# Retention over the prompt rewritten from one 512-token decay product to four 128-token chunks with a carried state

A Trainium2 kernel in raw Bass, reviewed for correctness before it was run.

## The reference

~~~python
import math
import jax, jax.numpy as jnp
from jax import lax
import numpy as np
D_MODEL = 2048
BATCH = 1
SEQ = 512
DEPTH = 1
DEC_BATCH = 8
DEC_SEQ = 1
PAST_LEN = 512
PAGE_SIZE = 128
ATTN_HEADS = 8
ATTN_HEAD_DIM = 128
IDX_HEADS = 16
IDX_HEAD_DIM = 64
TOPK_MAX = 256
Q_BLOCK = 128
RET_HEADS = 8
RET_DK = 128
RET_DV = 128
RET_CHUNK = 128
ROPE_BASE = 10000.0
D_FF = 4 * D_MODEL
EPS = 1e-6
MIX_WIDTH = ATTN_HEADS * ATTN_HEAD_DIM + RET_HEADS * RET_DV
PROJ_SPLITS = (ATTN_HEADS * ATTN_HEAD_DIM, ATTN_HEAD_DIM, ATTN_HEAD_DIM,
               IDX_HEADS * IDX_HEAD_DIM, IDX_HEAD_DIM, IDX_HEADS,
               RET_HEADS * RET_DK, RET_HEADS * RET_DK, RET_HEADS * RET_DV, RET_HEADS * RET_DV)
PROJ_WIDTH = sum(PROJ_SPLITS)
kernel_name = 'dsa_retention_parallel_hybrid_step'
def rmsnorm(x, g):
    xf = x.astype(jnp.float32)
    y = xf * lax.rsqrt(jnp.mean(jnp.square(xf), -1, keepdims=True) + EPS)
    return (y * g.astype(jnp.float32)).astype(x.dtype)
def layernorm(x, g, b):
    xf = x.astype(jnp.float32)
    mu = jnp.mean(xf, -1, keepdims=True)
    var = jnp.mean(jnp.square(xf - mu), -1, keepdims=True)
    y = (xf - mu) * lax.rsqrt(var + EPS) * g.astype(jnp.float32) + b.astype(jnp.float32)
    return y.astype(x.dtype)
def rotary(x, pos):
    half = x.shape[-1] // 2
    inv = ROPE_BASE ** (-jnp.arange(half, dtype=jnp.float32) / half)
    ang = pos[:, None] * inv[None, :]
    cos = jnp.cos(ang)[None, :, None, :]
    sin = jnp.sin(ang)[None, :, None, :]
    xf = x.astype(jnp.float32)
    x1, x2 = xf[..., :half], xf[..., half:]
    return jnp.concatenate([x1 * cos - x2 * sin, x2 * cos + x1 * sin], -1).astype(x.dtype)
def ret_log_gamma():
    return jnp.log1p(-jnp.exp2(-5.0 - jnp.arange(RET_HEADS, dtype=jnp.float32)))
def mixer_inputs(x, pos0, norm1_g, w_in, idx_k_norm_g, idx_k_norm_b):
    b, n, _ = x.shape
    h = rmsnorm(x, norm1_g)
    proj = h @ w_in
    cuts = np.cumsum(PROJ_SPLITS)[:-1].tolist()
    qa, ka, va, qi, ki, wi, qr, kr, vr, gr = jnp.split(proj, cuts, axis=-1)
    qa = qa.reshape(b, n, ATTN_HEADS, ATTN_HEAD_DIM)
    qi = qi.reshape(b, n, IDX_HEADS, IDX_HEAD_DIM)
    ki = layernorm(ki, idx_k_norm_g, idx_k_norm_b)
    wi = wi * (IDX_HEADS ** -0.5)
    pos = jnp.arange(n, dtype=jnp.float32) + pos0
    qr = rotary(qr.reshape(b, n, RET_HEADS, RET_DK), pos)
    kr = rotary(kr.reshape(b, n, RET_HEADS, RET_DK), pos) * (RET_DK ** -0.5)
    vr = vr.reshape(b, n, RET_HEADS, RET_DV)
    return qa, ka, va, qi, ki, wi, qr, kr, vr, gr
def dsa_attend(q, qi, wi, k, v, ki, q_pos0):
    b, nq = q.shape[:2]
    L = k.shape[1]
    k_sel = min(TOPK_MAX, L // 4)
    qb = Q_BLOCK if nq % Q_BLOCK == 0 else nq
    nb = nq // qb
    kpos = jnp.arange(L, dtype=jnp.int32)
    qpos = (jnp.arange(nq, dtype=jnp.int32) + q_pos0).reshape(nb, qb)
    kif = ki.astype(jnp.float32)
    def to_blocks(a):
        return a.reshape((b, nb, qb) + a.shape[2:]).swapaxes(0, 1)
    def block(args):
        qq, qqi, ww, pp = args
        s = jnp.einsum('bqhd,bkd->bqhk', qqi.astype(jnp.float32), kif)
        score = jnp.einsum('bqhk,bqh->bqk', jax.nn.relu(s), ww.astype(jnp.float32)) * (IDX_HEAD_DIM ** -0.5)
        causal = kpos[None, None, :] <= pp[None, :, None]
        score = jnp.where(causal, score, -jnp.inf)
        _, idx = lax.top_k(score, k_sel)
        kg = jax.vmap(lambda kk, ii: kk[ii])(k, idx)
        vg = jax.vmap(lambda vv, ii: vv[ii])(v, idx)
        valid = idx <= pp[None, :, None]
        sc = jnp.einsum('bqhd,bqkd->bqhk', qq, kg).astype(jnp.float32) * (ATTN_HEAD_DIM ** -0.5)
        sc = jnp.where(valid[:, :, None, :], sc, -jnp.inf)
        p = jax.nn.softmax(sc, axis=-1)
        return jnp.einsum('bqhk,bqkd->bqhd', p.astype(vg.dtype), vg)
    out = lax.map(block, (to_blocks(q), to_blocks(qi), to_blocks(wi), qpos))
    return out.swapaxes(0, 1).reshape(b, nq, ATTN_HEADS * ATTN_HEAD_DIM)
def ret_chunk(R, q, k, v, lg):
    q = q.astype(jnp.float32)
    k = k.astype(jnp.float32)
    v = v.astype(jnp.float32)
    n = q.shape[1]
    i = jnp.arange(n, dtype=jnp.float32)
    diff = i[:, None] - i[None, :]
    decay = jnp.where(diff[None] >= 0, jnp.exp(jnp.maximum(diff, 0.0)[None] * lg[:, None, None]), 0.0)
    inner = jnp.einsum('bhij,bjhe->bihe', jnp.einsum('bihd,bjhd->bhij', q, k) * decay[None], v)
    cross = jnp.einsum('bihd,bhde->bihe', q, R) * jnp.exp((i + 1.0)[:, None] * lg[None, :])[None, :, :, None]
    zeta = jnp.exp((n - 1.0 - i)[:, None] * lg[None, :])
    R_new = jnp.exp(n * lg)[None, :, None, None] * R + jnp.einsum('bjhd,bjhe,jh->bhde', k, v, zeta)
    return R_new, inner + cross
def retention_prompt(q, k, v):
    b, n = q.shape[:2]
    c = RET_CHUNK if n % RET_CHUNK == 0 else n
    nc = n // c
    lg = ret_log_gamma()
    def chunks(a):
        return a.reshape((b, nc, c) + a.shape[2:]).swapaxes(0, 1)
    R0 = jnp.zeros((b, RET_HEADS, RET_DK, RET_DV), jnp.float32)
    R, out = lax.scan(lambda R, xs: ret_chunk(R, xs[0], xs[1], xs[2], lg), R0, (chunks(q), chunks(k), chunks(v)))
    return out.swapaxes(0, 1).reshape(b, n, RET_HEADS, RET_DV), R
def finish(x, attn_o, ret_o, gr, w_out, norm2_g, w_up, w_down, final_norm_g):
    b, n, _ = x.shape
    rn = ret_o * lax.rsqrt(jnp.mean(jnp.square(ret_o), -1, keepdims=True) + EPS)
    rg = rn.reshape(b, n, RET_HEADS * RET_DV) * jax.nn.silu(gr.astype(jnp.float32))
    mixed = jnp.concatenate([attn_o.astype(x.dtype), rg.astype(x.dtype)], -1) @ w_out
    x = x + mixed
    u = rmsnorm(x, norm2_g) @ w_up
    x = x + jnp.square(jax.nn.relu(u)) @ w_down
    return rmsnorm(x, final_norm_g)
def gather_pages(cache, page_table):
    return cache[page_table].reshape(page_table.shape[0], -1, cache.shape[-1])
def setup_inputs(seed: int = 0) -> dict:
    key = jax.random.key(seed)
    ks = jax.random.split(key, 17)
    n_pages = PAST_LEN // PAGE_SIZE
    used = DEC_BATCH * n_pages
    n_pool = used + max(1, used // 4)
    f32 = jnp.float32
    gamma = 1.0 - jnp.exp2(-5.0 - jnp.arange(RET_HEADS, dtype=f32))
    ret_std = jnp.sqrt(1.0 / (1.0 - gamma ** 2)) * (RET_DK ** -0.5)
    page_table = jax.random.permutation(ks[6], n_pool)[:used].reshape(DEC_BATCH, n_pages).astype(jnp.int32)
    return {
        'x_prompt': jax.random.normal(ks[0], (BATCH, SEQ, D_MODEL), f32),
        'x_sample': jax.random.normal(ks[1], (DEC_BATCH, DEC_SEQ, D_MODEL), f32),
        'cache_k': jax.random.normal(ks[2], (n_pool, PAGE_SIZE, ATTN_HEAD_DIM), f32),
        'cache_v': jax.random.normal(ks[3], (n_pool, PAGE_SIZE, ATTN_HEAD_DIM), f32),
        'cache_idx_k': jax.random.normal(ks[4], (n_pool, PAGE_SIZE, IDX_HEAD_DIM), f32),
        'state_ret': jax.random.normal(ks[5], (DEC_BATCH, RET_HEADS, RET_DK, RET_DV), f32) * ret_std[None, :, None, None],
        'page_table': page_table,
        'norm1_g': 1.0 + 0.02 * jax.random.normal(ks[7], (D_MODEL,), f32),
        'w_in': jax.random.normal(ks[8], (D_MODEL, PROJ_WIDTH), f32) * (D_MODEL ** -0.5),
        'idx_k_norm_g': 1.0 + 0.02 * jax.random.normal(ks[9], (IDX_HEAD_DIM,), f32),
        'idx_k_norm_b': 0.02 * jax.random.normal(ks[10], (IDX_HEAD_DIM,), f32),
        'w_out': jax.random.normal(ks[11], (MIX_WIDTH, D_MODEL), f32) * (MIX_WIDTH ** -0.5),
        'norm2_g': 1.0 + 0.02 * jax.random.normal(ks[12], (D_MODEL,), f32),
        'w_up': jax.random.normal(ks[13], (D_MODEL, D_FF), f32) * (D_MODEL ** -0.5),
        'w_down': jax.random.normal(ks[14], (D_FF, D_MODEL), f32) * (D_FF ** -0.5),
        'final_norm_g': 1.0 + 0.02 * jax.random.normal(ks[15], (D_MODEL,), f32),
    }
def reference(x_prompt, x_sample, cache_k, cache_v, cache_idx_k, state_ret, page_table,
              norm1_g, w_in, idx_k_norm_g, idx_k_norm_b, w_out, norm2_g, w_up, w_down, final_norm_g):
    past_len = page_table.shape[1] * cache_k.shape[1]
    y_prompt = x_prompt
    y_sample = x_sample
    for _layer in range(DEPTH):
        qa, ka, va, qi, ki, wi, qr, kr, vr, gr = mixer_inputs(
            y_prompt, 0, norm1_g, w_in, idx_k_norm_g, idx_k_norm_b)
        attn_p = dsa_attend(qa, qi, wi, ka, va, ki, 0)
        ret_p, ret_state_p = retention_prompt(qr, kr, vr)
        y_prompt = finish(y_prompt, attn_p, ret_p, gr, w_out, norm2_g, w_up, w_down, final_norm_g)
        sqa, ska, sva, sqi, ski, swi, sqr, skr, svr, sgr = mixer_inputs(
            y_sample, past_len, norm1_g, w_in, idx_k_norm_g, idx_k_norm_b)
        k_all = jnp.concatenate([gather_pages(cache_k, page_table), ska.astype(cache_k.dtype)], 1)
        v_all = jnp.concatenate([gather_pages(cache_v, page_table), sva.astype(cache_v.dtype)], 1)
        ik_all = jnp.concatenate([gather_pages(cache_idx_k, page_table), ski.astype(cache_idx_k.dtype)], 1)
        attn_s = dsa_attend(sqa, sqi, swi, k_all, v_all, ik_all, past_len)
        ret_state_s, ret_s = ret_chunk(state_ret.astype(jnp.float32), sqr, skr, svr, ret_log_gamma())
        y_sample = finish(y_sample, attn_s, ret_s, sgr, w_out, norm2_g, w_up, w_down, final_norm_g)
    return (y_prompt, y_sample, ka, va, ki, ret_state_p, ska, sva, ski, ret_state_s)
_drawn_inputs = setup_inputs
def setup_inputs(seed=0):
    import zlib
    import numpy as np
    out = dict(_drawn_inputs(seed))
    spreads = {}
    factors = {'norm2_g': 3.364, 'final_norm_g': 2.733}
    for name, (base, spread) in spreads.items():
        noise = np.random.default_rng([zlib.crc32(name.encode()), seed]).standard_normal(out[name].shape)
        drawn = base * np.exp(spread * noise) if base else spread * noise
        out[name] = __import__('jax').numpy.asarray(drawn.astype(out[name].dtype))
    for name, factor in factors.items():
        out[name] = (out[name] * factor).astype(out[name].dtype)
    return out
~~~

## The kernel before

This version passed the check below.

Parts that the change does not touch are left out, as marked.

~~~python
from contextlib import ExitStack, contextmanager
import concourse.bass as bass
from concourse import mybir
P = 128
D = 2048
KT = D // P
NP_, NS = 512, 8
T = NP_ + NS
HT = T // 2
QB = NP_ // P
NH = 8
IH, ID = 16, 64
TOPK = 128
PAGES = 4
CL = PAGES * P
CW = CL + 2
DFF = 4 * D
CH = 8
THIRDS = (0, 32, 64)
K3 = THIRDS[2] + NS
EPS = 1e-6
MASKED = -1e30
TAKEN = -3.0e38
OFF_QA, OFF_KA, OFF_VA, OFF_QI = 0, 1024, 1152, 1280
OFF_KI, OFF_QR, OFF_KR, OFF_VR, OFF_GR = 2304, 2384, 3408, 4432, 5456
KIWI = ID + IH
RING = 4
TILE_QI, TILE_QA, TILE_VA, TILE_HEAD, TILE_OUT, TILE_MLP = 2, 10, 18, 19, 51, 67
TAKEN0 = 2
UNITS = 2 * TILE_MLP
SLOTS = 7
UP_GROUPS = DFF // (2 * P)
DOWN_GROUPS = 4
CHUNKS = DFF // (CH * P)
GROUPS = UP_GROUPS + CHUNKS * DOWN_GROUPS
SLOT0 = 2 * TILE_MLP
BLOCKS, DOWN_BLOCKS = 8, 6
S_W5, S_W11, S_W12, S_W6, S_W3, S_W7 = 1, 2, 3, 4, 5, 6
COMBO = (4, 1, 0, 2, 6, 3, 5)
TAIL_GROUP = GROUPS - DOWN_GROUPS
PIECES = [(0, 1, 0, 0), (1, 1, 2, 1), (0, 2, 0, 1), (0, 3, 1, 0), (1, 2, 3, 0), (0, 4, 1, 1), (0, 5, 2, 0), (1, 3, 3, 1)]
ACT_PIECES = 3
F32, F32R, BF16, I32 = mybir.dt.float32, mybir.dt.float32r, mybir.dt.bfloat16, mybir.dt.int32
ALU = mybir.AluOpType
ACT = mybir.ActivationFunctionType
X = mybir.AxisListType.X
# ... lines 47 to 69 left out
def build(nc, x_prompt, x_sample, cache_k, cache_v, cache_idx_k, state_ret, page_table, norm1_g, w_in,
          idx_k_norm_g, idx_k_norm_b, w_out, norm2_g, w_up, w_down, final_norm_g, shapes_const, rotary, decay,
          y_p, y_s, k_p, v_p, ik_p, rs_p, k_s, v_s, ik_s, rs_s):
    ctx = ExitStack()
    with ctx:
        BASE = 16512
        def at(name, offset, shape, dt=F32):
            return nc.alloc_sbuf_tensor_at(name, shape, dt, offset=BASE + offset)
        def sem(name):
            return ctx.enter_context(nc.semaphore(name))
# ... lines 80 to 88 left out
        vpages = at("vpages", M0 + 16640, [P, NS * PAGES, P])
        R0 = 140928
        xr = at("xr", R0, [P, KT, T])
        qi = at("qi", R0, [P, 8, T])
        qa = at("qa", R0 + 16640, [P, NH, T])
        ipages = at("ipages", R0 + 16640, [P, NS * PAGES, ID])
        relu_p = at("relu_p", R0 + 16640 + 8192, [P, 2, NP_])
        ki_dup = at("ki_dup", R0 + 16640 + 12288, [P, 5, 2 * ID])
        kt_b = at("kt_b", R0, [P, 2, CW])
        am_s = at("am_s", R0 + 4128, [64, CW])
        p_s = at("p_s", R0 + 6208, [64, CW])
        pt_s = at("pt_s", R0 + 8288, [P, PAGES, 64])
        diag_s = at("diag_s", R0 + 9312, [64, 64])
        pown_s = at("pown_s", R0 + 9568, [NS, 64])
        vt = at("vt", R0 + 9856, [P, T])
        relu_s = at("relu_s", R0, [P, 2, 257])
        rq = at("rq", R0, [P, T])
        rk = at("rk", R0 + 2080, [P, T])
        rv = at("rv", R0 + 4160, [P, T])
        rg = at("rg", R0 + 6240, [P, T])
        dh = at("dh", R0 + 8320, [P, NP_])
        ro = at("ro", R0 + 10368, [P, T])
        rs = at("rs", R0 + 12448, [P, NS, P])
        S0 = 174208
        o = S0
        small = {}
        for name, shape, dt, nbytes in (
                ("rb", [P, T], F32, 2080), ("ones", [P, P], F32, 512), ("gcol", [P, 48], F32, 192),
                ("st", [P, 88], F32, 352), ("const", [P, 376], F32, 1504), ("kt", [P, T], F32, 2080),
                ("vtok", [P, QB, P], F32, 2048), ("vs", [NS, P], F32, 512), ("kit", [P, T], F32, 2080),
                ("wi", [P, 5, IH], F32, 320), ("am", [P, QB - 1, NP_], BF16, 3072), ("pt_i", [1, 32], I32, 128)):
            if name == "am":
                AM_OFFSET = o - S0
            small[name] = at(name, o, shape, dt)
            o += nbytes
        rb, ones, gcol, st, const, kt, vtok, vs, kit, wi, am, pt_i = small.values()
        assert o <= S0 + 14880
        kit_o = at("kit_o", S0 + AM_OFFSET, [P, NP_])
        cs = at("cs", 189088, [P, 2, T])
        H0 = 193248
        xs_in = at("xs_in", H0, [NS, D])
        graw = at("graw", H0 + 8192, [48, P])
        lng = at("lng", H0 + 8704, [P, 2, ID])
        rdiag = at("rdiag", H0 + 11296, [P, 5, P])
        kout = at("kout", H0, [P, QB, P])
        kout_s = at("kout_s", H0 + 2048, [NS, P])
        zw = at("zw", H0 + 5120, [NS, NS, IH])
        kiwi = at("kiwi", H0 + 11296, [KIWI, T])
        ki5 = at("ki5", H0 + 13376, [P, 5, KIWI])
        xc = at("xc", H0 + 14976, [P, 5, ID])
        sq5 = at("sq5", H0 + 16256, [P, 5, ID])
        score = at("score", H0, [P, QB - 1, NP_])
        score_s = at("score_s", H0 + 6144, [NS, CW])
        qam = at("qam", H0 + 8224, [P, NS * 72])
        kis = at("kis", H0 + 10528, [P, 2, 2, 257])
        qis = at("qis", H0 + 14656, [P, NS * 144])
        wis = at("wis", H0 + 19264, [P, NS])
        p_h = at("p_h", H0, [P, 1280])
        sd_h = at("sd_h", H0, [P, 1280])
        pt_h = at("pt_h", H0 + 5120, [P, 1280])
        vbd = at("vbd", H0 + 5120, [K3, NS, P], F32R)
        ktok = at("ktok", H0 + 10240, [P, QB, P])
        rst = at("rst", H0 + 10240, [P, P])
        ks_tok = at("ks_tok", H0 + 12288, [K3, P], F32R)
        vtok_r = at("vtok_r", H0 + 12800, [P, QB, P])
        vs_tok = at("vs_tok", H0 + 14848, [K3, P], F32R)
        qc = at("qc", H0 + 15360, [P, NP_])
        t2 = at("t2", H0 + 17408, [P, T])
        PIECE = 8320
        ssum = at("ssum", S0 + 3648, [P, T])
        raw = at("raw", S0 + 5728, [P, BLOCKS, 8, P])
        assert S0 + 5728 + BLOCKS * 4096 <= 212864
        HI = S0 + 30304
        assert HI + PIECE <= 212864
# ... lines 163 to 173 left out
        t3_hi = at("t3_hi", 7 * PIECE, [P, 8, HT], F32R)
        x_lo = at("x_lo", R0, [P, KT, T], F32R)
        hb = at("hb", 66560, [P, 5, HT])
        ht = at("ht", 66560 + 5216, [P, 2, HT])
# ... lines 178 to 195 left out
        Z = ctx.enter_context(nc.psum_tensor("psum", [P, 8, 512], F32))
        G, B = Z[:, 0:4, :], Z[:, 4:8, :]
# ... lines 198 to 200 left out
        def halves(x):
            return x.rearrange("p (a b) -> p a b", a=2)
        def one(i):
            return bass.ds(i, 1)
        def row(x, i):
            return x[:, one(i), :].rearrange("p o n -> p (o n)")
        QOFF = [0, 128, 384, 768]
        KOFF = [0, 512, 896, 1152]
        xt_dram = nc.dram_tensor("x_transposed", (P, KT, T), F32).ap()
        x2_dram = nc.dram_tensor("x_mixed", (P, KT, T), F32).ap()
        hid_dram = nc.dram_tensor("hidden_blocks", (UP_GROUPS, P, 7, 2, HT), F32).ap()
# ... lines 212 to 300 left out
        def _(sp):
# ... lines 302 to 313 left out
            load_unit(1, 1, rows(w_in, 1, OFF_KA))
            sp.dma_start(pt_i[:, :], page_table.rearrange("b j -> (b j)")[None, :]).then_inc(s_pt, 16)
            load_unit(0, 2, rows(w_in, 0, OFF_KI, KIWI), KIWI)
            load_unit(1, 3, rows(w_in, 1, OFF_KI, KIWI), KIWI)
# ... lines 318 to 320 left out
            def load_page(j, *caches):
                page = sp.value_load(pt_i[0:1, one(j)])
                for dst, cache, s in caches:
                    sp.dma_start(dst[:, one(j), :], cache[one(page), :, :].rearrange("a p d -> p a d")).then_inc(s, 16)
            qi_unit(0, 0)
            qi_unit(0, 1)
# ... lines 327 to 330 left out
            with sp.Fori(1, 4) as i:
                for u in range(4):
                    qi_unit(i, u)
                    for v in range(3 if u < 2 else 2):
                        load_page(10 * i + (0, 3, 6, 8)[u] + v - 10, (ipages, cache_idx_k, s_pi))
            for j in range(30, NS * PAGES):
                load_page(j, (ipages, cache_idx_k, s_pi))
            with sp.Fori(0, 4) as i:
                for u in range(4):
                    load_unit(u % 2, unit_of(TILE_QA) + 4 * i + u, rows(w_in, u % 2, OFF_QA + 256 * i + P * (u // 2)))
                    for v in range(2):
                        load_page(8 * i + 2 * u + v, (kpages, cache_k, s_pk), (vpages, cache_v, s_pv))
            load_unit(0, unit_of(TILE_VA), rows(w_in, 0, OFF_VA))
            load_unit(1, unit_of(TILE_VA) + 1, rows(w_in, 1, OFF_VA))
            with sp.Fori(0, NH) as i:
                for u in range(8):
                    off = (OFF_VR, OFF_QR, OFF_KR, OFF_GR)[u // 2]
                    load_unit(u % 2, unit_of(TILE_HEAD) + 8 * i + u, rows(w_in, u % 2, off + P * i))
                    if u == 4:
                        sp.wait_ge(s_head, i + 1)
                        sp.dma_start(dh[:, :], decay[one(i), :, :].rearrange("a p n -> (a p) n")).then_inc(s_dh, 16)
                        sp.wait_ge(s_rso, 16 * i + 16)
                        sp.dma_start(rs[:, :, :], state_ret[:, one(i), :, :].rearrange("b a d e -> d (b a) e")
                                     ).then_inc(s_rs, 16)
            for n, (t, half) in enumerate(((0, 0), (1, 0), (0, 1), (1, 1))):
                load_unit(n % 2, unit_of(TILE_OUT) + n, rows(w_out, half, P * t))
            def out_units(i):
                for u in range(4):
                    load_unit(u % 2, unit_of(TILE_OUT) + 4 * i + u, rows(w_out, u % 2, 256 * i + P * (u // 2)))
            def load_block(g, which):
                b, count = blk_of(g, which)
                before = had_block(g, which)
                if before:
                    pg, was = before
                    sp.wait_ge(s_lo, lo_pool(pg, (0, 6, 2, 3)[was]))
                    sp.wait_ge(s_sum, summed(pg, (S_W5, S_W7, S_W6, S_W3)[was]))
                nn, kk = int(which[0]) - 1, int(which[1]) - 1
                if is_up(g):
                    col = 2 * P * g + P * nn
                    src = w_up.rearrange("(k two p) c -> two p k c", two=2, p=P)[kk, :, :, col:col + P]
                    dst = raw[:, b, :, :]
                else:
                    c, gg = divmod(g - UP_GROUPS, DOWN_GROUPS)
                    col = 4 * P * gg + 2 * P * nn
# ... lines 375 to 502 left out
        def _(pe):
            def unit(n, slot, hi, lo, out, first, last, k0=0, cols=P, ready=None):
                pe.wait_ge(s_lo, n + 1)
                for k in range(8):
# ... lines 507 to 513 left out
                return last_mm
            def tile(m, m_static, n, base_unit, cols=P, ready=None, between=None):
                out = pair(m_static % 2)[0:cols]
                if m_static >= 2:
# ... lines 518 to 531 left out
            def h2_split(k):
                pe.wait_ge(s_t2, k + 1)
            def turn(out, x, n):
                return nc.tensor.transpose(out, x, ident[0:n, 0:n])
            def mm(out, lhsT, rhs, start=True, stop=True):
                return nc.tensor.matmul(out, lhsT, rhs, start=start, stop=stop, skip_group_check=True)
            pe.wait_ge(s_cst, 16)
# ... lines 539 to 542 left out
            pe.wait_ge(s_gr, 48)
            turn(G[:, 1, 0:48], graw[:, :], 48).then_inc(s_gt, 1)
            for tb in range(QB):
                pe.wait_ge(s_x[tb], 16)
# ... lines 547 to 553 left out
            def spread_rms():
                pe.wait_ge(s_diag, 1)
                for tb in range(QB):
                    mm(B[:, 0, tb * P:(tb + 1) * P], ones[:, :], rdiag[:, tb, :])
                mm(B[:, 1, 0:NS], ones[0:NS, :], rdiag[0:NS, 4, 0:NS]).then_inc(s_rbm, 1)
            def turn_tokens(src, rows_, m, b):
                pe.wait_ge(s_evac, m + 1)
                for tb in range(QB):
                    last = turn(B[:, b, tb * rows_:(tb + 1) * rows_], src[:, tb * P:(tb + 1) * P], rows_)
                last.then_inc(s_y, 1)
                turn(B[0:NS, b + 1, 0:rows_], src[:, NP_:T], rows_).then_inc(s_y, 1)
            def turn_kiwi():
                pe.wait_ge(s_rbd, 1)
                turn_tokens(kiwi, KIWI, 1, 0)
            def turn_index_keys():
# ... lines 569 to 573 left out
                turn(B[:, 1, 0:NS], ki_dup[0:NS, 4, :], NS)
                turn(B[:, 1, NS:2 * NS], zw[:, :, :].rearrange("b c h -> b (c h)"), NS).then_inc(s_kit, 1)
            def qi_tile(t, **kw):
                tile(TILE_QI + t, TILE_QI + t, unit_of(TILE_QI + t), unit_of(TILE_QI + t), **kw)
# ... lines 578 to 624 left out
            for step in range(NS + 1):
# ... lines 626 to 640 left out
                if step == 2:
                    pe.wait_ge(s_ams, 1)
                    for half in range(2):
                        last = mm(G[0:64, 2 + half, 0:257], expand, score_s[:, 257 * half:257 * half + 257])
                    last.then_inc(s_ax, 1)
            def turn_sample_probs():
                pe.wait_ge(s_ps, 1)
                for g in range(PAGES):
                    last = turn(B[:, 0, g * 64:(g + 1) * 64], p_s[:, g * P:(g + 1) * P], 64)
                last.then_inc(s_apt, 1)
                pe.wait_ge(s_dg, 1)
                mm(B[0:NS, 1, 0:64], fold, diag_s[:, :]).then_inc(s_apt, 1)
            tile(TILE_VA, TILE_VA, unit_of(TILE_VA), unit_of(TILE_VA), between=turn_sample_probs)
            pe.wait_ge(s_xd, TAKEN0)
            pe.wait_ge(s_pv, 16 * NS * PAGES)
            for b in range(NS):
                for g in range(PAGES):
                    mm(B[:, 0, NH * b:NH * b + NH], vpages[:, PAGES * b + g, :], pt_s[:, g, NH * b:NH * b + NH],
                       start=(g == 0), stop=(g == PAGES - 1))
            turn_tokens(vt, P, TILE_VA, 2)
            pe.wait_ge(s_yd, 6)
            mm(B[:, 1, 0:64], vs[:, :], pown_s[:, :]).then_inc(s_so, 1)
            with pe.Fori(0, NH) as i:
                m0, n0 = TILE_HEAD + 4 * i, unit_of(TILE_HEAD) + 8 * i
                e0 = 24 * i
                def head_tile(u, between=None):
                    tile(m0 + u, TILE_HEAD + u, n0 + 2 * u, unit_of(TILE_HEAD) + 2 * u, between=between)
                def fill(e):
                    pe.wait_ge(s_xd, e0 + TAKEN0 + max(e - 3, 0))
                    return e % 4
                def values_and_scores():
                    pe.wait_ge(s_evac, m0 + 1)
                    pe.wait_ge(s_head, i + 1)
                    x = fill(0)
                    for k in range(QB):
                        last = turn(B[:, x, k * P:(k + 1) * P], rv[:, k * P:(k + 1) * P], P)
                    last.then_inc(s_xp, 1)
                    turn(B[0:NS, fill(1), 0:P], rv[:, NP_:T], P).then_inc(s_xp, 1)
                    pe.wait_ge(s_qc, i + 1)
                    for b in range(QB):
                        mm(B[:, fill(2 + b), 0:P * (b + 1)], qc[:, b * P:(b + 1) * P], kt[:, 0:P * (b + 1)]
                           ).then_inc(s_xp, 1)
                def output_and_decay():
                    x = fill(10)
                    pe.wait_ge(s_xd, e0 + TAKEN0 + 10)
                    for k in range(QB):
                        last = mm(B[:, x, k * P:NP_], vtok[:, k, :], pt_h[:, KOFF[k]:KOFF[k] + NP_ - k * P],
                                  start=(k == 0), stop=(k == QB - 1))
                    last.then_inc(s_xp, 1)
                    pe.wait_ge(s_rk, i + 1)
                    for k in range(QB):
                        mm(B[:, fill(11 + k), 0:NP_ - k * P], rk[:, k * P:(k + 1) * P], rq[:, k * P:NP_]
                           ).then_inc(s_xp, 1)
                    x = fill(15)
                    for k in range(QB):
                        last = turn(B[:, x, k * P:(k + 1) * P], rk[:, k * P:(k + 1) * P], P)
                    last.then_inc(s_xp, 1)
                    turn(B[0:NS, fill(16), 0:P], rk[:, NP_:T], P).then_inc(s_xp, 1)
                head_tile(0)
                head_tile(1, between=values_and_scores)
                head_tile(2)
                pe.wait_ge(s_pn, i + 1)
                for k in range(QB):
                    x = fill(6 + k)
                    for b in range(k, QB):
                        last = turn(B[:, x, (b - k) * P:(b - k + 1) * P],
                                    p_h[:, QOFF[b] + k * P:QOFF[b] + (k + 1) * P], P)
                    last.then_inc(s_xp, 1)
                head_tile(3, between=output_and_decay)
                pe.wait_ge(s_vbd, i + 1)
                for j in range(2):
                    x = fill(17 + j)
                    pe.wait_ge(s_xd, e0 + TAKEN0 + 17)
                    mm(B[:, x, :], ks_tok[:, :], vbd[:, 4 * j:4 * j + 4, :]).then_inc(s_xp, 1)
                x = fill(19)
                for k in range(QB):
                    last = mm(B[:, x, k * P:NP_], vtok_r[:, k, :], sd_h[:, KOFF[k]:KOFF[k] + NP_ - k * P],
                              start=(k == 0), stop=(k == QB - 1))
                last.then_inc(s_xp, 1)
                x = fill(20)
                for k in range(QB):
                    last = mm(B[:, x, 0:P], ktok[:, k, :], vtok_r[:, k, :], start=(k == 0), stop=(k == QB - 1))
                last.then_inc(s_xp, 1)
                x = fill(21)
                pe.wait_ge(s_xd, e0 + TAKEN0 + 19)
                for b in range(NS):
                    last = mm(B[:, x, b:b + 1], rs[:, b, :], rq[:, NP_ + b:NP_ + b + 1])
                last.then_inc(s_xp, 1)
                for n, cols in enumerate((slice(0, NP_), slice(NP_, T))):
                    pe.wait_ge(s_sq, 2 * i + 1 + n)
                    mm(B[:, fill(22 + n), 0:cols.stop - cols.start], ones[:, :], rv[:, cols]).then_inc(s_xp, 1)
            for n, (t, half) in enumerate(((0, 0), (1, 0), (0, 1), (1, 1))):
                if half == 0:
                    pe.wait_ge(s_evac, TILE_OUT + t - 1)
                n += unit_of(TILE_OUT)
                unit(n, n % RING, a_hi, a_lo, pair((TILE_OUT + t) % 2), half == 0, half == 1, 8 * half,
                     ready=mixed_split).then_inc(s_used, 1)
            for t in range(2, KT - 2):
                m = TILE_OUT + t
                tile(m, m, unit_of(m), unit_of(m))
# ... lines 741 to 746 left out
            def spread_squares():
                pe.wait_ge(s_n2, KT + 1)
                for half in range(2):
                    last = mm(Z[:, half, 0:HT], ones[:, :], ssum[:, half * HT:(half + 1) * HT])
                last.then_inc(s_n2m, 1)
            def product(g, s, out, moving_hi, moving_lo, per, start, ready=None, half=0, of=1):
                slot = ring(SLOTS * g + s)
                for k in range(per):
# ... lines 755 to 757 left out
                    for part, (w, a) in enumerate(((w_hi, moving_hi), (w_hi, moving_lo), (w_lo, moving_hi))):
                        last = mm(out, w[:, slot, at_, :], a(k), start=(start and k == 0 and part == 0),
                                  stop=(k == per - 1 and part == 2))
                return last
            def weights_ready(g, s):
                if s in (S_W5, S_W6, S_W3):
                    pe.wait_ge(s_ld, lo_dve(g, s))
                else:
                    pe.wait_ge(s_lo, lo_pool(g, s))
            def tokens_of(s):
# ... lines 768 to 778 left out
            def block_split(n):
                def ready(k):
                    if k in (0, 7):
                        pe.wait_ge(s_bld, n if k == 0 else n + 3)
                return ready
            def up(g):
                a, x = 3, 4
                for s in range(SLOTS):
# ... lines 787 to 808 left out
                    product(g, s, Z[:, bank, 0:HT], hi, lo, 8, s in (0, 1, 2, 3),
                            ready={0: pair_split, 2: block_split(1), 3: block_split(2), 4: block_split(3)}.get(s)
                            if g == 0 else None).then_inc(s_used, 1)
            def turn_rows(f, b=6):
                pe.wait_ge(s_yt, f + 1)
                for tb in range(QB):
                    turn(Z[:, b, tb * P:(tb + 1) * P], yt[:, f % 4, tb * P:(tb + 1) * P], P)
                turn(Z[0:NS, b + 1, 0:P], yt[:, f % 4, NP_:T], P).then_inc(s_yx, 1)
            def down(g):
                c, gg = divmod(g - UP_GROUPS, DOWN_GROUPS)
# ... lines 819 to 874 left out
        def _(act):
# ... lines 876 to 909 left out
            for n, g in enumerate((idx_k_norm_g, idx_k_norm_b)):
                act.dma_start(lng[:, n, :], g[None, :].to_broadcast([P, ID])).then_inc(s_lng, 16)
            for n in range(4, 10):
                if n == 6:
# ... lines 914 to 957 left out
            def act_head(i, last=False):
# ... lines 959 to 969 left out
                    act_fn(p_h[:, n], p_h[:, n], ACT.Exp, bias=st[:, 25 + b:26 + b],
                           accum_out=st[:, 29 + b:30 + b]).then_inc(s_exp, 1)
                high(base + 2, i8)
                high(base + 3, i8)
                swap(TILE_HEAD + 1 + 4 * i, (TILE_HEAD + 1) % 2)
                high(base + 4, i8)
                high(base + 5, i8)
                act.wait_ge(s_rq, i + 1)
                swap(TILE_HEAD + 2 + 4 * i, TILE_HEAD % 2)
                high(base + 6, i8)
                high(base + 7, i8)
                act.wait_ge(s_evac, TILE_HEAD + 4 * i + 4)
                act_fn(t2[:, :], rg[:, :], ACT.Tanh, scale=0.5).then_inc(s_th, 1)
                if last:
                    mixed(0, 4)
                act.wait_ge(s_xd, 24 * i + TAKEN0 + 20)
                act_fn(rv[:, 0:NP_], ro[:, 0:NP_], ACT.Square).then_inc(s_sq, 1)
                act.wait_ge(s_xd, 24 * i + TAKEN0 + 22)
                act_fn(rv[:, NP_:T], ro[:, NP_:T], ACT.Square).then_inc(s_sq, 1)
                act.dma_start(rs_p[0, one(i), :, :].rearrange("a d e -> (a d) e"), rst[:, :]).then_inc(s_rst, 16)
                act.dma_start(rs_s[:, one(i), :, :].rearrange("b a d e -> d (b a) e"), rs[:, :, :]).then_inc(s_rso, 16)
                if last:
                    mixed(4, 5)
                act.wait_ge(s_xd, 24 * i + TAKEN0 + 24)
                act_fn(rk[:, :], rv[:, :], ACT.Sqrt).then_inc(s_hs, 1)
            with act.Fori(0, NH - 1) as i:
                act_head(i)
            act_head(NH - 1, last=True)
            mixed(5, KT - 1)
            act.wait_ge(s_head, NH + 1)
            mixed(KT - 1, KT)
# ... lines 1001 to 1013 left out
            def h2_kept(j):
                act.wait_ge(s_kept[j % 2], 16 * (j // 2 + 1))
                if j < 7:
                    act.wait_ge(s_n2, 2 * j + 3)
                else:
                    act.wait_ge(s_n2, KT)
                    act.wait_ge(s_sqx, 1)
# ... lines 1021 to 1023 left out
                ins.then_inc(s_h2, 1)
            def high_slot(g, s, which=None):
                n = SLOTS * g + s
                act.wait_ge(s_used, done(n - RING))
# ... lines 1028 to 1093 left out
            def squared(f):
                act.wait_ge(s_td, taken_dve(TAIL_GROUP + f // 4, "XY" if f % 4 < 2 else "A3"))
                if f >= 2:
                    act.wait_ge(s_ssq2, f - 1)
# ... lines 1098 to 1179 left out
        def _(dve):
            v = nc.vector
            step = Chain(dve, s_chain)
            def newton(y, var, t, done=None):
                step(v.reciprocal(y, y))
                step(v.tensor_tensor(t, var, y, ALU.mult))
# ... lines 1186 to 1365 left out
            step(v.reciprocal(st[0:64, 44:45], st[0:64, 43:44]))
            v.tensor_scalar(p_s[:, :], p_s[:, :], st[0:64, 44:45], None, ALU.mult).then_inc(s_ps, 1)
            dve.wait_ge(s_ps, 1)
            v.tensor_scalar(diag_s[:, :], ident[0:64, 0:64], p_s[:, CL:CL + 1], None, ALU.mult).then_inc(s_dg, 1)
            dve.wait_ge(s_apt, 1)
            v.tensor_copy(pt_s[:, :, :], B[:, 0, 0:256].rearrange("p (k n) -> p k n", n=64)).then_inc(s_xd, 1)
            dve.wait_ge(s_apt, 2)
            v.tensor_copy(pown_s[:, :], B[0:NS, 1, 0:64]).then_inc(s_xd, 1)
            scaled(halves(vt[:, :]), TILE_VA, TILE_VA % 2)
            dve.wait_ge(s_y, 5)
# ... lines 1376 to 1381 left out
            v.tensor_tensor(mix[:, 0:NH, NP_:T], o_own, mix[:, 0:NH, NP_:T], ALU.add).then_inc(s_head, 1)
            def split_thirds(out, x, parts):
                hi = out[0:NS, :]
                step(v.tensor_copy(hi, x))
                for r, part in list(zip(THIRDS, parts))[1:]:
                    dst = out[r:r + NS, :]
                    last = v.tensor_copy(dst, x) if part == "hi" else v.tensor_tensor(dst, x, hi.bitcast(F32), ALU.subtract)
                return last
            v.memset(ks_tok[:, :].bitcast(F32), 0.0)
            step(v.memset(vs_tok[:, :].bitcast(F32), 0.0))
            with step.loop(NH, 14) as i:
                m0, e0 = TILE_HEAD + 4 * i, 24 * i
                def full(e):
                    dve.wait_ge(s_xp, e0 + e + 1)
                    return e % 4
                def rotate(out, m, p, s_out, nth, c):
# ... lines 1398 to 1404 left out
                    v.tensor_tensor(out, out, t2[:, :], ALU.add).then_inc(s_out, 1)
                v.tensor_copy(st[:, 37:41], zeta[:, :, one(i)].rearrange("p k o -> p (k o)"))
                step(v.tensor_copy(st[:, 41:42], gamma[:, one(i)]))
                v.tensor_copy(qc[:, :], row(qa, i)[:, 0:NP_]).then_inc(s_qc, 1)
                scaled(halves(rv[:, :]), m0, TILE_HEAD % 2)
                v.tensor_copy(vtok_r[:, :, :], B[:, full(0), :].rearrange("p (k d) -> p k d", d=P)).then_inc(s_xd, 1)
                split_thirds(vs_tok, B[0:NS, full(1), 0:P], ("hi", "lo", "hi")).then_inc(s_xd, 1)
                for b in range(QB):
                    n = slice(QOFF[b], QOFF[b] + P * (b + 1))
                    x = full(2 + b)
                    v.scalar_tensor_tensor(out=p_h[:, n], in0=B[:, x, 0:P * (b + 1)], scalar=scale,
                                           in1=cmask if b == 0 else am[:, b - 1, 0:P * (b + 1)],
                                           op0=ALU.mult, op1=ALU.add).then_inc(s_xd, 1)
                    dve.wait_ge(s_xd, e0 + TAKEN0 + b + 3)
                    v.tensor_reduce(st[:, 25 + b:26 + b], p_h[:, n], X, ALU.max, negate=True).then_inc(s_nm, 1)
                for b in range(QB):
                    n = slice(QOFF[b], QOFF[b] + P * (b + 1))
                    dve.wait_ge(s_exp, 4 * i + b + 1)
                    step(v.reciprocal(st[:, 33 + b:34 + b], st[:, 29 + b:30 + b]))
                    last = v.tensor_scalar(p_h[:, n], p_h[:, n], st[:, 33 + b:34 + b], None, ALU.mult)
                last.then_inc(s_pn, 1)
                rotate(rq[:, :], m0 + 1, (TILE_HEAD + 1) % 2, s_rq, 1, 1.0)
                for k in range(QB):
                    n = NP_ - k * P
                    v.tensor_copy(pt_h[:, KOFF[k]:KOFF[k] + n], B[:, full(6 + k), 0:n]).then_inc(s_xd, 1)
                rotate(rk[:, :], m0 + 2, TILE_HEAD % 2, s_rk, 2, P ** -0.5)
                v.tensor_copy(row(mix, i)[:, 0:NP_], B[:, full(10), :]).then_inc(s_xd, 1)
                dve.wait_ge(s_dh, 16 * i + 16)
                for k in range(QB):
                    n = NP_ - k * P
                    v.tensor_tensor(sd_h[:, KOFF[k]:KOFF[k] + n], B[:, full(11 + k), 0:n], dh[:, 0:n], ALU.mult
                                    ).then_inc(s_xd, 1)
                dve.wait_ge(s_rst, 16 * i + 16)
                v.tensor_tensor(ktok[:, :, :], B[:, full(15), :].rearrange("p (k d) -> p k d", d=P),
                                st[:, 37:41].unsqueeze(2).to_broadcast([P, QB, P]), ALU.mult).then_inc(s_xd, 1)
                split_thirds(ks_tok, B[0:NS, full(16), 0:P], ("hi", "hi", "lo")).then_inc(s_xd, 1)
                v.tensor_tensor(vbd[:, :, :], vs_tok[:, :].bitcast(F32).unsqueeze(1).to_broadcast([K3, NS, P]),
                                ident3.unsqueeze(2).to_broadcast([K3, NS, P]), ALU.mult).then_inc(s_vbd, 1)
                scaled(halves(rg[:, :]), m0 + 3, (TILE_HEAD + 1) % 2)
                dve.wait_ge(s_rs, 16 * i + 16)
                for j in range(2):
                    r4 = rs[:, 4 * j:4 * j + 4, :]
                    v.scalar_tensor_tensor(out=r4, in0=r4, scalar=st[:, 41:42],
                                           in1=B[:, full(17 + j), :].rearrange("p (b e) -> p b e", e=P),
                                           op0=ALU.mult, op1=ALU.add).then_inc(s_xd, 1)
                v.tensor_copy(ro[:, 0:NP_], B[:, full(19), :]).then_inc(s_xd, 1)
                v.tensor_copy(rst[:, :], B[:, full(20), 0:P]).then_inc(s_xd, 1)
                v.tensor_copy(ro[:, NP_:T], B[:, full(21), 0:NS]).then_inc(s_xd, 1)
                for n, cols in enumerate((slice(0, NP_), slice(NP_, T))):
                    v.tensor_scalar(rv[:, cols], B[:, full(22 + n), 0:cols.stop - cols.start], 1.0 / P, EPS,
                                    ALU.mult, ALU.add).then_inc(s_xd, 1)
                dve.wait_ge(s_th, i + 1)
                step(v.scalar_tensor_tensor(out=rg[:, :], in0=t2[:, :], scalar=1.0, in1=rg[:, :],
                                            op0=ALU.add, op1=ALU.mult))
                dve.wait_ge(s_hs, i + 1)
                newton(rk[:, :], rv[:, :], rq[:, :])
                step(v.tensor_tensor(rk[:, :], rk[:, :], ro[:, :], ALU.mult))
                v.scalar_tensor_tensor(out=row(mix, i + NH), in0=rk[:, :], scalar=0.5, in1=rg[:, :],
                                       op0=ALU.mult, op1=ALU.mult).then_inc(s_head, 1)
            for k in range(NH, KT):
                dve.wait_ge(s_t1h, k + 1)
                v.tensor_tensor(a_lo[:, k, :], mix[:, k, :], a_hi[:, k, :].bitcast(F32), ALU.subtract
# ... lines 1467 to 1469 left out
            def sum5(g):
                (b22, n22), (b21, n21) = (blk_of(g, x) for x in ("22", "21"))
                dve.wait_ge(s_blk[b21], n21)
                if g:
                    dve.wait_ge(s_s22, g)
                    x = weight_sum(g)
                    v.tensor_tensor(x, x, flat(raw[:, b21, :, :]), ALU.add).then_inc(s_sum, 1)
                else:
                    dve.wait_ge(s_blk[b22], n22)
                    v.tensor_tensor(weight_sum(g), flat(raw[:, b21, :, :]), flat(raw[:, b22, :, :]), ALU.add
# ... lines 1480 to 1486 left out
            def add_block(g, s, which):
                b, count = blk_of(g, which)
                dve.wait_ge(s_blk[b], count)
                dve.wait_ge(s_ld, lo_dve(g, S_W5 if s == S_W6 else S_W6))
                x = weight_sum(g)
                v.tensor_tensor(x, x, flat(raw[:, b, :, :]), ALU.add).then_inc(s_sum, 1)
# ... lines 1493 to 1508 left out
            def add_square(t):
# ... lines 1510 to 1513 left out
                v.tensor_tensor(ssum[:, :], ssum[:, :], sq[:, :], ALU.add).then_inc(s_n2, 1)
            def sums_of_pair(j, between=None):
                dve.wait_ge(s_hx, j + 1)
                if j:
# ... lines 1518 to 1538 left out
            def t2_of_pairs(first, last):
                dve.wait_ge(s_t3, last)
                dve.wait_ge(s_used, SLOT0 - 2)
                v.scalar_tensor_tensor(out=t2_sum[:, first:last, :], in0=blocks[:, 0, first:last, 0:HT], scalar=-1.0,
                                       in1=blocks[:, 0, first:last, HT:T], op0=ALU.mult, op1=ALU.subtract
                                       ).then_inc(s_t2s, 1)
            def block_low(out, x, hi, n):
                dve.wait_ge(s_bh, n)
                v.tensor_tensor(out, x, hi.bitcast(F32), ALU.subtract).then_inc(s_bld, 1)
            def last_square():
                xt = xr[:, KT - 1, :]
# ... lines 1550 to 1602 left out
            def hidden_scaled(g):
                dve.wait_ge(s_rel, g + 1)
                x = squares_of(g)[:, 0:4 * HT].rearrange("p (q n) -> p q n", q=2)
                v.tensor_tensor(x, x, rb[:, :].unsqueeze(1).to_broadcast([P, 2, T]), ALU.mult).then_inc(s_scl, 1)
            def hidden_sums(g):
                h = squares_of(g).rearrange("p (c n) -> p c n", c=5)
# ... lines 1609 to 1622 left out
            def finished(f):
                if f >= 4:
                    dve.wait_ge(s_yx, f - 3)
                v.tensor_scalar(yt[:, f % 4, :], xr[:, f, :], gf[:, f:f + 1], None, ALU.mult).then_inc(s_yt, 1)
            def add_final_square(f):
                dve.wait_ge(s_sqf, f + 1)
# ... lines 1629 to 1743 left out
            for s, _, tb, half in PIECES:
                if s == 0:
                    x = out_t[:, tb, half * D // 2:(half + 1) * D // 2]
                    v.tensor_scalar(x, x, st[:, 75 + tb:76 + tb], None, ALU.mult).then_inc(s_fin[0], 1)
_INS = ['x_prompt', 'x_sample', 'cache_k', 'cache_v', 'cache_idx_k', 'state_ret', 'page_table', 'norm1_g', 'w_in',
        'idx_k_norm_g', 'idx_k_norm_b', 'w_out', 'norm2_g', 'w_up', 'w_down', 'final_norm_g']
_OUTS = [(1, 512, 2048), (8, 1, 2048), (1, 512, 128), (1, 512, 128), (1, 512, 64), (1, 8, 128, 128),
# ... lines 1751 to 1773 left out
def kernel(**inputs):
# ... lines 1775 to 1784 left out
    for name, a in arrays.items():
        args.append(nc.dram_tensor(name, a.shape, _mybir.dt.from_np(a.dtype), kind="ExternalInput").ap())
    for i, shape in enumerate(_OUTS):
        args.append(nc.dram_tensor(f"out_{i}_dram", shape, _mybir.dt.float32, kind="ExternalOutput").ap())
# ... lines 1789 to 1792 left out
~~~

## The change

The prompt's retention no longer forms all ten causal 128×128 score blocks for each head. It forms only the four diagonal blocks, multiplies them by a 128-column decay tile, and adds the earlier chunks through a running state `rc` applied to decayed queries `qd`. The last state of the recurrence is the returned state `rst`, so the separate accumulation over all keys goes away. The 24 PSUM hand-offs per head are renumbered, and the new buffers sit in space that `sd_h` and `dh` used to fill.

~~~diff
--- before.py
+++ after.py
@@ -105,9 +105,10 @@
         rq = at("rq", R0, [P, T])
         rk = at("rk", R0 + 2080, [P, T])
         rv = at("rv", R0 + 4160, [P, T])
         rg = at("rg", R0 + 6240, [P, T])
-        dh = at("dh", R0 + 8320, [P, NP_])
+        dh = at("dh", R0 + 8320, [P, P])
+        gq = at("gq", R0 + 8320 + 512, [P, P])
         ro = at("ro", R0 + 10368, [P, T])
         rs = at("rs", R0 + 12448, [P, NS, P])
         S0 = 174208
         o = S0
@@ -143,9 +144,11 @@
         kis = at("kis", H0 + 10528, [P, 2, 2, 257])
         qis = at("qis", H0 + 14656, [P, NS * 144])
         wis = at("wis", H0 + 19264, [P, NS])
         p_h = at("p_h", H0, [P, 1280])
-        sd_h = at("sd_h", H0, [P, 1280])
+        sd_h = at("sd_h", H0, [P, NP_])
+        rc = at("rc", H0 + 2048, [P, QB - 1, P])
+        qd = at("qd", H0 + 3584, [P, QB - 1, P])
         pt_h = at("pt_h", H0 + 5120, [P, 1280])
         vbd = at("vbd", H0 + 5120, [K3, NS, P], F32R)
         ktok = at("ktok", H0 + 10240, [P, QB, P])
         rst = at("rst", H0 + 10240, [P, P])
@@ -347,9 +350,11 @@
                     off = (OFF_VR, OFF_QR, OFF_KR, OFF_GR)[u // 2]
                     load_unit(u % 2, unit_of(TILE_HEAD) + 8 * i + u, rows(w_in, u % 2, off + P * i))
                     if u == 4:
                         sp.wait_ge(s_head, i + 1)
-                        sp.dma_start(dh[:, :], decay[one(i), :, :].rearrange("a p n -> (a p) n")).then_inc(s_dh, 16)
+                        sp.dma_start(dh[:, :], decay[one(i), :, 0:P].rearrange("a p n -> (a p) n")).then_inc(s_dh, 16)
+                        sp.dma_start(gq[:, :], decay[one(i), 0:1, 1:P + 1].rearrange("a p n -> (a p) n").to_broadcast([P, P])
+                                     ).then_inc(s_dh, 16)
                         sp.wait_ge(s_rso, 16 * i + 16)
                         sp.dma_start(rs[:, :, :], state_ret[:, one(i), :, :].rearrange("b a d e -> d (b a) e")
                                      ).then_inc(s_rs, 16)
             for n, (t, half) in enumerate(((0, 0), (1, 0), (0, 1), (1, 1))):
@@ -687,16 +692,17 @@
                         last = mm(B[:, x, k * P:NP_], vtok[:, k, :], pt_h[:, KOFF[k]:KOFF[k] + NP_ - k * P],
                                   start=(k == 0), stop=(k == QB - 1))
                     last.then_inc(s_xp, 1)
                     pe.wait_ge(s_rk, i + 1)
+                    x = fill(11)
                     for k in range(QB):
-                        mm(B[:, fill(11 + k), 0:NP_ - k * P], rk[:, k * P:(k + 1) * P], rq[:, k * P:NP_]
-                           ).then_inc(s_xp, 1)
-                    x = fill(15)
+                        last = mm(B[:, x, k * P:(k + 1) * P], rk[:, k * P:(k + 1) * P], rq[:, k * P:(k + 1) * P])
+                    last.then_inc(s_xp, 1)
+                    x = fill(12)
                     for k in range(QB):
                         last = turn(B[:, x, k * P:(k + 1) * P], rk[:, k * P:(k + 1) * P], P)
                     last.then_inc(s_xp, 1)
-                    turn(B[0:NS, fill(16), 0:P], rk[:, NP_:T], P).then_inc(s_xp, 1)
+                    turn(B[0:NS, fill(13), 0:P], rk[:, NP_:T], P).then_inc(s_xp, 1)
                 head_tile(0)
                 head_tile(1, between=values_and_scores)
                 head_tile(2)
                 pe.wait_ge(s_pn, i + 1)
@@ -706,24 +712,22 @@
                         last = turn(B[:, x, (b - k) * P:(b - k + 1) * P],
                                     p_h[:, QOFF[b] + k * P:QOFF[b] + (k + 1) * P], P)
                     last.then_inc(s_xp, 1)
                 head_tile(3, between=output_and_decay)
+                pe.wait_ge(s_xd, e0 + TAKEN0 + 13)
+                for k in range(QB):
+                    mm(B[:, fill(14 + k), 0:P], ktok[:, k, :], vtok_r[:, k, :]).then_inc(s_xp, 1)
                 pe.wait_ge(s_vbd, i + 1)
                 for j in range(2):
-                    x = fill(17 + j)
-                    pe.wait_ge(s_xd, e0 + TAKEN0 + 17)
-                    mm(B[:, x, :], ks_tok[:, :], vbd[:, 4 * j:4 * j + 4, :]).then_inc(s_xp, 1)
-                x = fill(19)
-                for k in range(QB):
-                    last = mm(B[:, x, k * P:NP_], vtok_r[:, k, :], sd_h[:, KOFF[k]:KOFF[k] + NP_ - k * P],
-                              start=(k == 0), stop=(k == QB - 1))
-                last.then_inc(s_xp, 1)
+                    mm(B[:, fill(18 + j), :], ks_tok[:, :], vbd[:, 4 * j:4 * j + 4, :]).then_inc(s_xp, 1)
                 x = fill(20)
                 for k in range(QB):
-                    last = mm(B[:, x, 0:P], ktok[:, k, :], vtok_r[:, k, :], start=(k == 0), stop=(k == QB - 1))
+                    last = mm(B[:, x, k * P:(k + 1) * P], vtok_r[:, k, :], sd_h[:, k * P:(k + 1) * P], stop=(k == 0))
+                    if k:
+                        last = mm(B[:, x, k * P:(k + 1) * P], rc[:, k - 1, :], qd[:, k - 1, :], start=False)
                 last.then_inc(s_xp, 1)
                 x = fill(21)
-                pe.wait_ge(s_xd, e0 + TAKEN0 + 19)
+                pe.wait_ge(s_xd, e0 + TAKEN0 + 20)
                 for b in range(NS):
                     last = mm(B[:, x, b:b + 1], rs[:, b, :], rq[:, NP_ + b:NP_ + b + 1])
                 last.then_inc(s_xp, 1)
                 for n, cols in enumerate((slice(0, NP_), slice(NP_, T))):
@@ -981,9 +985,9 @@
                 act.wait_ge(s_evac, TILE_HEAD + 4 * i + 4)
                 act_fn(t2[:, :], rg[:, :], ACT.Tanh, scale=0.5).then_inc(s_th, 1)
                 if last:
                     mixed(0, 4)
-                act.wait_ge(s_xd, 24 * i + TAKEN0 + 20)
+                act.wait_ge(s_xd, 24 * i + TAKEN0 + 21)
                 act_fn(rv[:, 0:NP_], ro[:, 0:NP_], ACT.Square).then_inc(s_sq, 1)
                 act.wait_ge(s_xd, 24 * i + TAKEN0 + 22)
                 act_fn(rv[:, NP_:T], ro[:, NP_:T], ACT.Square).then_inc(s_sq, 1)
                 act.dma_start(rs_p[0, one(i), :, :].rearrange("a d e -> (a d) e"), rst[:, :]).then_inc(s_rst, 16)
@@ -1428,28 +1432,35 @@
                     n = NP_ - k * P
                     v.tensor_copy(pt_h[:, KOFF[k]:KOFF[k] + n], B[:, full(6 + k), 0:n]).then_inc(s_xd, 1)
                 rotate(rk[:, :], m0 + 2, TILE_HEAD % 2, s_rk, 2, P ** -0.5)
                 v.tensor_copy(row(mix, i)[:, 0:NP_], B[:, full(10), :]).then_inc(s_xd, 1)
-                dve.wait_ge(s_dh, 16 * i + 16)
-                for k in range(QB):
-                    n = NP_ - k * P
-                    v.tensor_tensor(sd_h[:, KOFF[k]:KOFF[k] + n], B[:, full(11 + k), 0:n], dh[:, 0:n], ALU.mult
-                                    ).then_inc(s_xd, 1)
+                dve.wait_ge(s_dh, 32 * i + 32)
+                v.tensor_tensor(sd_h[:, :].rearrange("p (k n) -> p k n", n=P),
+                                B[:, full(11), :].rearrange("p (k n) -> p k n", n=P),
+                                dh[:, :].unsqueeze(1).to_broadcast([P, QB, P]), ALU.mult).then_inc(s_xd, 1)
                 dve.wait_ge(s_rst, 16 * i + 16)
-                v.tensor_tensor(ktok[:, :, :], B[:, full(15), :].rearrange("p (k d) -> p k d", d=P),
-                                st[:, 37:41].unsqueeze(2).to_broadcast([P, QB, P]), ALU.mult).then_inc(s_xd, 1)
-                split_thirds(ks_tok, B[0:NS, full(16), 0:P], ("hi", "hi", "lo")).then_inc(s_xd, 1)
+                v.tensor_scalar(ktok[:, :, :], B[:, full(12), :].rearrange("p (k d) -> p k d", d=P),
+                                st[:, 40:41], None, ALU.mult).then_inc(s_xd, 1)
+                split_thirds(ks_tok, B[0:NS, full(13), 0:P], ("hi", "hi", "lo")).then_inc(s_xd, 1)
+                v.tensor_tensor(qd[:, :, :], rq[:, P:NP_].rearrange("p (k n) -> p k n", n=P),
+                                gq[:, :].unsqueeze(1).to_broadcast([P, QB - 1, P]), ALU.mult)
                 v.tensor_tensor(vbd[:, :, :], vs_tok[:, :].bitcast(F32).unsqueeze(1).to_broadcast([K3, NS, P]),
                                 ident3.unsqueeze(2).to_broadcast([K3, NS, P]), ALU.mult).then_inc(s_vbd, 1)
                 scaled(halves(rg[:, :]), m0 + 3, (TILE_HEAD + 1) % 2)
+                v.tensor_copy(rc[:, 0, :], B[:, full(14), 0:P]).then_inc(s_xd, 1)
+                for k in range(1, QB):
+                    x = full(14 + k)
+                    dve.wait_ge(s_xd, e0 + TAKEN0 + 14 + k)
+                    v.scalar_tensor_tensor(out=rc[:, k, :] if k < QB - 1 else rst[:, :], in0=rc[:, k - 1, :],
+                                           scalar=gq[:, P - 1:P], in1=B[:, x, 0:P], op0=ALU.mult, op1=ALU.add
+                                           ).then_inc(s_xd, 1)
                 dve.wait_ge(s_rs, 16 * i + 16)
                 for j in range(2):
                     r4 = rs[:, 4 * j:4 * j + 4, :]
                     v.scalar_tensor_tensor(out=r4, in0=r4, scalar=st[:, 41:42],
-                                           in1=B[:, full(17 + j), :].rearrange("p (b e) -> p b e", e=P),
+                                           in1=B[:, full(18 + j), :].rearrange("p (b e) -> p b e", e=P),
                                            op0=ALU.mult, op1=ALU.add).then_inc(s_xd, 1)
-                v.tensor_copy(ro[:, 0:NP_], B[:, full(19), :]).then_inc(s_xd, 1)
-                v.tensor_copy(rst[:, :], B[:, full(20), 0:P]).then_inc(s_xd, 1)
+                v.tensor_copy(ro[:, 0:NP_], B[:, full(20), :]).then_inc(s_xd, 1)
                 v.tensor_copy(ro[:, NP_:T], B[:, full(21), 0:NS]).then_inc(s_xd, 1)
                 for n, cols in enumerate((slice(0, NP_), slice(NP_, T))):
                     v.tensor_scalar(rv[:, cols], B[:, full(22 + n), 0:cols.stop - cols.start], 1.0 / P, EPS,
                                     ALU.mult, ALU.add).then_inc(s_xd, 1)
~~~

## The check

The check is the build for the chip, then a run in the instruction-level simulator with its race detector on. The run must end, and the outputs must be finite and agree with the reference within bounds. The ways it can end:

A. it passes
B. a data race: two accesses to the same memory (SBUF, PSUM or DRAM) that nothing orders, a PSUM bank conflict among them
C. a semaphore race: a wait that different increments can meet, or an increment or clear that is not ordered with a wait and can change what the wait sees
D. deadlock or hang: instructions wait on each other for ever, whether the build finds the cycle, the simulator stops, or the run times out
E. NaN or inf turns up in an output or on the way
F. wrong values: finite, but they differ from the reference by more than the check allows
G. a read of memory that was never written or still holds another tile's data, or an access out of bounds
H. the build refuses the kernel: no space, an operand or instruction that the hardware rules do not allow, or a check of the builder such as low-precision accumulation
I. the chip stops the program with an error

## The review, before the run

**Hand-off counts.** PE raises `s_xp` once each for events 11 (diagonal scores), 12 and 13 (key transposes), 14–17 (chunk states), 18–19 (sample outer products), 20 (output), 21, 22 and 23. DVE takes them in the same order: `sd_h`, `ktok`, `ks_tok`, `rc[0]`, then `rc[1]`, `rc[2]`, `rst`, then two `rs`, two `ro`, two `rv`. With events 0–10 unchanged, that is 24 on both sides, so `e0 = 24 * i` holds on every trip. `fill(e)` waits for e-3 taken events, which is exactly the consumption of event e-4 in the same bank.

**Operands ready on PE.**
- `ktok` is event 12, and `pe.wait_ge(s_xd, e0 + TAKEN0 + 13)` covers it.
- Event 20 reads `rc[0..2]`, written at events 14–16. `fill(20)` waits for 17 taken, so `rc[2]` is complete.
- `qd` has no increment of its own. It precedes `vbd` on DVE, and PE waits on `s_vbd`. The normalised `p_h` blocks already rely on this, since only the last one raises `s_pn`.
- `rs` is updated at events 18 and 19. The wait before event 21 is now 20.
- ACT squares `ro` after 21 taken, and `ro[:, 0:NP_]` is event 20.

**Same-engine dependences on DVE.** Each recurrence step waits for `e0 + TAKEN0 + 14 + k`, that is 15, 16 and 17, which is exactly the previous `rc` write. `qd` reads `rq` after `full(11)`. PE raised that event after `s_rk`, which follows the `rq` rotation. No `step` call is added or removed, so `step.loop(NH, 14)` still matches.

**Overlays.**
- `sd_h` is H0..2048, `rc` 2048..3584, `qd` 3584..5120, all inside the old 5120 bytes shared with `p_h`. DVE has passed `full(9)` before writing any of them, so the transposes of `p_h` are finished. The next head's `p_h` writes come after `full(20)`.
- `rst` shares its start with `ktok[:, 0, :]` and is now written at event 17. `full(17)` proves that all four `ktok` products have finished. The earlier outgoing DMA is covered by the `s_rst` wait before `ktok`.
- `dh` and `gq` end at R0+9344, inside the old `dh`. SP reloads both only after `s_head >= i + 1`, and all their readers are on DVE before that increment.

**DMA count.** Two transfers of 16 per head against `32 * i + 32`. The next pair cannot start until the head is done, so neither a partial pair nor a later transfer can satisfy the wait.

**PSUM accumulation.** Event 20 opens and closes four column groups one after another in one bank. A later `start` clears only bits, and the earlier sums are already complete. Within k = 1..3, the `start=False` product follows directly on the same columns, so it adds. The `vpages` loop, which passed, already uses sequential groups in one bank. All 512 columns are written before the copy.

**Deadlock.** DVE's `scaled(halves(rg…))` waits for tile 3. PE finishes that tile needing nothing later than event 10's consumption and `s_rk`. Events 14–17 need at most 14 taken, which DVE reaches before `rg`. Event 18 then needs `rc[0]` only.

**Mathematics.** The old use of `decay` fixes it as gamma^(n-p), so row 0, columns 1..128, gives gamma^(n+1), and `gq[:, P-1:P]` is gamma^128. `st[:, 40:41]` is zeta's last block, gamma^(127-p). `qd[:, k-1]` holds chunk k and `rc[:, k-1]` the state before it. Both products give [e, n]. This is the reference's `ret_chunk` with n = 128, and `rst` is its final state.

**Operand rules.** Each new DVE operation has at most one PSUM tensor, everything is fp32, and the chunk operands start at partition 0.

**Least trusted place.** The `gq` load merges two size-1 dimensions at a dynamic head index and then broadcasts. `lng` uses the same broadcast, and `state_ret` uses a size-1 merge with a dynamic slice, so both parts have precedent.

Chances: A 88%, B 4%, C 1%, D 1%, E 1%, F 2%, G 1%, H 2%, I 0%.

Forecast: A

## The result

The version passed the check. It also gave the right result on a Trainium2 chip.

## Which parts matter

Each of these was run through the same check:

- the change without its part at lines 710 to 725 (from `pe.wait_ge(s_vbd, i + 1)`) of the kernel before: was refused by the build ("IndexError: slice (Some(512), Some(896), None) for dimension 1 is out of range [0, 512] for [128, 512] /   line 1802, in kernel: build(nc, *args) /   line 507, in build: @block.tensor")
- the change without its part at lines 985 to 1440 (from `act.wait_ge(s_xd, 24 * i + TAKEN0 + 20)`) of the kernel before: was refused by the build ("IndexError: slice (Some(0), Some(512), None) for dimension 1 is out of range [0, 128] for [128, 128] /   line 1799, in kernel: build(nc, *args) /   line 1183, in build: @block.vector")

## Why

The change holds because the 24 hand-offs per head were renumbered the same way on all three engines, and every wait that names a renumbered hand-off moved with it. Below, event e is the PE's increment of `s_xp` number e in a head. "n taken" means `s_xd` has reached `24 * i + TAKEN0 + n`, so events 0 to n-1 have been consumed.

**Chunk products.** `fill(14)` alone asks for 11 taken, which covers neither `sd_h` (event 11) nor `ktok` (event 12). The added `pe.wait_ge(s_xd, e0 + TAKEN0 + 13)` covers `ktok`. Without it, the PE could read `ktok` while it is being written.

**The recurrence on the Vector engine.** `full(14 + k)` shows that the PE has produced the next product, not that `rc[:, k - 1, :]` has landed: `fill(17)`, the latest, needs only 14 taken. `dve.wait_ge(s_xd, e0 + TAKEN0 + 14 + k)` asks for 15, 16 and 17 taken, which is the previous state each time. The Trainium skill's page "VectorE: DVE Perf Modes" says that program order alone does not make such a same-engine read safe.

**The output bank.** Event 20 reads `rc[:, 0, :]` to `rc[:, 2, :]`, which are written for events 14 to 16. `fill(20)` asks for 17 taken, so all three are complete. `sd_h` is older still.

`qd` has no increment of its own. It precedes the `vbd` product on the Vector engine, and the PE waits on `s_vbd`.

Four column groups share the bank one after another. The start of a later group clears written-bits over the bank but no data, by the skill's page "PSUM — Partial Sum Buffer". Each `start=False` product directly follows its own start on the same columns. Issuing all four starts first would have let later starts clear the earlier groups' bits. The second products of groups 1 and 2 would then overwrite their columns, giving finite but wrong values.

**Moved waits.**
- The PE's wait before event 21 went from 19 to 20, because the second half of `rs` is now event 19.
- ACT's wait before the first `Square` went from 20 to 21, because `ro[:, 0:NP_]` is now event 20.

Either old number would have left a read unordered with the write it needs.

**Overlays.** `sd_h`, `rc` and `qd` exactly fill the 5120 bytes of `p_h`, and the Vector engine writes them after `full(9)`. The next head's `p_h` comes after `full(20)`. `rst` lies on `ktok[:, 0, :]` but is written after `full(17)`, the last read of `ktok`. ACT sends `rst` out after 22 taken.

**Numbers.** With `decay` as gamma^(n-p), row 0 from column 1 gives gamma^1 to gamma^128. The query factor and the step factor `gq[:, P - 1:P]` therefore come from one load. `st[:, 40:41]` holds gamma^(127-p), the key factor of a 128-token chunk.

**What the runs decide.** The full version passed the check and was right on the chip. Both runs with a part left out stopped in the build:
- With the old PE lines 710 to 725, `KOFF[1]` slices 512 to 896 out of an `sd_h` that is now 512 wide.
- With the old ACT and Vector lines 985 to 1440, a 512-column slice is taken of a `dh` that is now 128 wide.

They show that the shapes bind the parts together. They say nothing of any single wait. Versions with one wait removed or left at its old number, and the reordered starts, were not run. The tables that fill `decay` and `zeta` are left out above, so their layouts are inferred from their use and from the passing values.

## On a chip

This version also gave the right result on a Trainium2 chip, so for that run little is left open. The Trainium skill's page "DMA: Bandwidth & Descriptors" says that partial counts of a shared semaphore do not tell which bytes have landed, and the code waits for the full `32 * i + 32`.

## The review in hindsight

The forecast was right. The deciding step was to renumber the events for producer and consumer and then test each wait against the new numbers: 13 for `ktok`, 15 to 17 for the recurrence, 17 for `rc[:, 2, :]`, 20 for `rs` and 21 for `ro`. That closed the likeliest faults, a wait left at its old number and a same-engine read without a semaphore.

The overlay step was also sound. It placed each new buffer inside the bytes of the old one and named the event that frees them, including `rst` on top of `ktok`.

One check is missing. `rst` moved from event 20 to event 17, and the review names what protects the write but not what orders ACT's outgoing transfer of `rst` after it. The line is in the code: `act.wait_ge(s_xd, 24 * i + TAKEN0 + 22)` stands before that `dma_start`. The conclusion does not change.

The statement that the old use "fixes" `decay` as gamma^(n-p) is an inference from the formula, since the table itself is left out above. The passing values agree with it.

## What to carry to other kernels

When hand-offs that share one counting semaphore are renumbered, list each event with its producer and consumer, then recompute every wait on every engine, including waits on lines that otherwise look unchanged. A ring's own wait is set for the reuse of the bank, so check separately that the operands made by recent events are covered. A value carried from one Vector instruction to the next needs a wait that covers its write, or an explicit drain between the two. When several accumulation groups share a PSUM bank, finish each before the next one starts.
